# A change to a kernel

A Trainium2 kernel in Tile for eight cores. Each change is traced through the code before it is run; then its result is given, and at the end why.

## The inputs

From the reference program:

~~~python
D_MODEL = 1024
BATCH = 1
SEQ = 256
DEPTH = 2
PLE_DIM = 256
MIX_WIDTH = D_MODEL
RET_HEAD_DIM = 128
RET_HEADS = (MIX_WIDTH // 2) // RET_HEAD_DIM
RET_WIDTH = RET_HEADS * RET_HEAD_DIM
MOBA_HEAD_DIM = 128
MOBA_HEADS = (MIX_WIDTH - RET_WIDTH) // MOBA_HEAD_DIM
MOBA_WIDTH = MOBA_HEADS * MOBA_HEAD_DIM
SPLIT_SIZES = [RET_WIDTH] * 4 + [MOBA_WIDTH] * 4
IN_WIDTH = sum(SPLIT_SIZES)
RET_CHUNK = 128
MOBA_BLOCK = 256
MOBA_TOPK = 3
MOBA_Q_CHUNK = 64
N_BUCKETS = 32
MAX_DISTANCE = 2048
ROPE_THETA = 10000.0
EPS = 1e-6
NEG_INF = -1e30
kernel_name = "hymba_retention_moba_hybrid"
_drawn_inputs = setup_float32
def setup_float32(seed: int = 0) -> dict:
    key = jax.random.key(0)
    ks = jax.random.split(key, 12)
    f = jnp.float32
    nrm = jax.random.normal
    return {
        "x": nrm(ks[0], (BATCH, SEQ, D_MODEL), f),
        "p": nrm(ks[1], (DEPTH, BATCH, SEQ, PLE_DIM), f),
        "norm_g": 1.0 + 0.02 * nrm(ks[2], (DEPTH, D_MODEL), f),
        "w_in": nrm(ks[3], (DEPTH, D_MODEL, IN_WIDTH), f) * D_MODEL ** -0.5,
        "ret_norm_g": 1.0 + 0.02 * nrm(ks[4], (DEPTH, RET_WIDTH), f),
        "q_norm_g": 1.0 + 0.02 * nrm(ks[5], (DEPTH, MOBA_HEAD_DIM), f),
        "k_norm_g": 1.0 + 0.02 * nrm(ks[6], (DEPTH, MOBA_HEAD_DIM), f),
        "rel_bias": 0.5 * nrm(ks[7], (N_BUCKETS, MOBA_HEADS), f),
        "w_out": nrm(ks[8], (DEPTH, MIX_WIDTH, D_MODEL), f) * MIX_WIDTH ** -0.5,
        "w_ple": nrm(ks[9], (DEPTH, PLE_DIM, D_MODEL), f) * PLE_DIM ** -0.5,
        "ple_norm_g": 1.0 + 0.02 * nrm(ks[10], (DEPTH, D_MODEL), f),
        "w_ple_gate": nrm(ks[11], (DEPTH, D_MODEL, D_MODEL), f) * D_MODEL ** -0.5,
    }
def setup_float32(seed=0):
    import zlib
    import numpy as np
    out = dict(_drawn_inputs(seed))
    spreads = {}
    factors = {'ret_norm_g': 5.927,
     'q_norm_g': 8.0,
     'k_norm_g': 8.0,
     'ple_norm_g': 4.621,
     'rel_bias': 5.015}
    for name, (base, spread) in spreads.items():
        noise = np.random.default_rng([zlib.crc32(name.encode()), seed]).standard_normal(out[name].shape)
        drawn = base * np.exp(spread * noise) if base else spread * noise
        out[name] = __import__('jax').numpy.asarray(drawn.astype(out[name].dtype))
    for name, factor in factors.items():
        out[name] = (out[name] * factor).astype(out[name].dtype)
    return out
def setup_inputs():
    return {k: jnp.asarray(v).astype(jnp.bfloat16) for k, v in setup_float32(0).items()}
~~~

## The kernel

This version passes the check below. Parts that the changes do not touch are left out, as marked.

~~~python
import contextlib
import math
import ml_dtypes
import numpy as np
import concourse.bass as bass
from concourse import mybir
BF = mybir.dt.bfloat16
F32 = mybir.dt.float32
I32 = mybir.dt.int32
AF = mybir.ActivationFunctionType
OP = mybir.AluOpType
GROUPS = [list(range(8))]
EPS = 1e-6
S = 256
ALL = ("core_a", "core_b", "hbm")
DM = 1024
def input_shard_spec():
    return {
        "w_in": (None, None, "core_a"),
        "rel_bias": (None, ("core_b", "hbm")),
        "ret_norm_g": (None, ("core_b", "hbm")),
        "w_out": (None, None, ALL),
        "w_ple_gate": (None, None, ALL),
        "w_ple": (None, None, ALL),
        "ple_norm_g": (None, ALL),
    }
NCOL = 24
F_TAB = NCOL + 256 + 256
# ... lines 29 to 31 left out
    half = 64
# ... lines 33 to 70 left out
def bucket_onehot():
    oh = np.zeros((33, 384), np.float32)
    for k in range(384):
        dist = 255 - k
        if dist < 0:
            oh[32, k] = 1.0
        elif dist < 16:
            oh[dist, k] = 1.0
        else:
            v = np.float32(np.log(np.float32(dist) / np.float32(16))) / np.float32(math.log(2048 / 16)) * np.float32(16)
            oh[min(31, 16 + int(v)), k] = 1.0
    return oh
LAT = {
# ... lines 84 to 89 left out
class Plan:
    def __init__(self, nbanks=7):
        self.ops, self.lastw, self.readers = [], {}, {}
        self.nbanks = nbanks
    def add(self, eng, cost, reads, writes, fn, q=0.0, net=False, bias=0.0, gate=False):
        r, w = reads.split(), writes.split()
        if eng == "P":
            cost = 0.03 + cost * 0.62
        preds = set()
        for n in r + w:
            if n in self.lastw:
                preds.add(self.lastw[n])
        for n in w:
            preds.update(self.readers.get(n, ()))
        i = len(self.ops)
        for n in w:
            self.lastw[n] = i
            self.readers[n] = []
        for n in r:
            if n not in w:
                self.readers.setdefault(n, []).append(i)
        self.ops.append(dict(eng=eng, cost=cost, preds=preds, fn=fn, q=q, net=net, bias=bias, gate=gate,
                             banks=[n for n in dict.fromkeys(r + w) if n[0] == "#"]))
    def run(self, banks):
# ... lines 114 to 119 left out
        def tail(o):
            if not o["q"]:
                return o["cost"]
            return o["cost"] + o["q"] + (0.6 if o["net"] else 1.6)
        prio = [0.0] * n
        for i in reversed(range(n)):
            o = ops[i]
            best = 0.0
            for s_ in succ[i]:
                best = max(best, prio[s_] + (0.0 if o["q"] else LAT.get((o["eng"], ops[s_]["eng"]), 0.0)))
            prio[i] = best + tail(o) + o["bias"]
        uses = {}
        for i, o in enumerate(ops):
            for b in o["banks"]:
                uses[b] = uses.get(b, 0) + 1
        free = [(0.0, k) for k in range(self.nbanks)]
        held, lastuse = {}, {}
        npred = [len(o["preds"]) for o in ops]
        ready = [i for i in range(n) if npred[i] == 0]
        done = [0.0] * n
        fin = [0.0] * n
        te, qfree, order = {}, 0.0, []
        start = [0.0] * n
        def est(i):
            o = ops[i]
            t = te.get(o["eng"], T0[o["eng"]])
            for p in o["preds"]:
                if o["gate"] and ops[p]["net"]:
                    t = max(t, start[p] + ops[p]["cost"])
                    continue
                t = max(t, done[p] + (0.0 if ops[p]["q"] else LAT.get((ops[p]["eng"], o["eng"]), 0.0)))
            need = [b for b in o["banks"] if b not in held]
            if need:
                if len(need) > len(free):
                    return None
                t = max(t, sorted(free)[len(need) - 1][0] + 0.1)
            return t
        while ready:
            cand = [(e, i) for e, i in ((est(i), i) for i in ready) if e is not None]
            assert cand, "no PSUM bank free"
            e0, i0 = min(cand, key=lambda c: (c[0], -prio[c[1]]))
# ... lines 161 to 170 left out
            start[i] = e
            if eng == "P" and e < 5.0:
                o["cost"] = (o["cost"] - 0.03) / 0.62
            te[eng] = e + o["cost"]
            if o["q"]:
                qs = max(qfree, te[eng] + (0.45 if o["net"] else 0.65))
                qfree = qs + o["q"]
                done[i] = qfree + (0.15 if o["net"] else 0.96)
            else:
                done[i] = te[eng]
            for b in o["banks"]:
                if uses[b] == 0:
                    free.append((te[eng], held.pop(b)))
# ... lines 184 to 218 left out
def kernel(tc, ins, outs):
# ... lines 220 to 226 left out
    rope_d = nc.inline_tensor(np.ascontiguousarray(tabs[:, :, NCOL + 256:]).reshape(8 * 128, 256), name="core_rope")
# ... lines 228 to 230 left out
    with contextlib.ExitStack() as st:
        cp = st.enter_context(tc.sbuf_pool(name="const", bufs=1))
        ps = st.enter_context(tc.psum_pool(name="ps", bufs=1))
        banks = [ps.tile([128, 512], F32, name=f"bank{k}") for k in range(8)]
        def T(shape, dt, name):
            return cp.tile(shape, dt, name=name)
        x_sb = [T([128, DM], BF, f"x_sb{t}") for t in range(2)]
        wqk = [[T([128, 4, 2, 128], BF, f"wqk{l}{h}") for h in range(2)] for l in range(2)]
        wvz = [[T([128, 4, 2, 128], BF, f"wvz{l}{h}") for h in range(2)] for l in range(2)]
        wo = [T([128, 8, 128], BF, f"wo{l}") for l in range(2)]
        wg = [T([128, 8, 128], BF, f"wg{l}") for l in range(2)]
        wpl = T([128, 2, 2, 128], BF, "wpl")
        tab = T([128, NCOL], F32, "tab")
        mask = T([128, 256], BF, "mask")
        rope = T([128, 256], F32, "rope")
        ident = T([128, 128], BF, "ident")
        identf = T([128, 128], F32, "identf")
        oh = T([33, 384], BF, "oh")
        rb = T([33, 1], BF, "rb")
        vrow = T([16, 128], BF, "vrow")
        rows1 = T([1, 512], BF, "rows1")
# ... lines 252 to 255 left out
        ones = T([128, 128], BF, "ones")
        onesf = T([8, 128], F32, "onesf")
# ... lines 258 to 261 left out
        LT = [(l, t) for l in range(2) for t in range(2)]
        D = {}
        for l, t in LT:
            D["os", l, t] = T([128, 128], BF, f"os{l}{t}")
            D["oA", l, t] = T([128, 8, 128], BF, f"oA{l}{t}")
            D["x1s", l, t] = T([128, 128], BF, f"x1s{l}{t}")
            D["x1A", l, t] = T([128, 8, 128], BF, f"x1A{l}{t}")
            D["r1s", l, t] = T([1, 128], F32, f"r1s{l}{t}")
            D["r1A", l, t] = T([8, 128], F32, f"r1A{l}{t}")
            D["x2s", l, t] = T([128, 128], BF, f"x2s{l}{t}")
            D["x2A", l, t] = T([128, 8, 128], BF, f"x2A{l}{t}")
            if l == 0:
                D["r2s", l, t] = T([1, 128], F32, f"r2s{l}{t}")
                D["r2A", l, t] = T([8, 128], F32, f"r2A{l}{t}")
        for l in range(2):
            D["prs", l, 0] = T([2, 128], F32, f"prs{l}")
            D["prA", l, 0] = T([16, 128], F32, f"prA{l}")
        outs_ = [d[:] for (n, _, _), d in D.items() if n.endswith("A")]
        cc = st.enter_context(tc.collective(replica_groups=GROUPS, shared_outs=outs_, sems=len(outs_)))
        sems = list(cc.sems)
        st.enter_context(tc.manual_schedule())
        L = Plan()
        add = L.add
        def bf(bank, n):
            return bank[:].bitcast(BF)[:, 0:n]
        def gather(name, l, t, rows=False):
            def fn(B):
                o, i = D[name + "A", l, t], D[name + "s", l, t]
                sem = sems.pop(0)
                n = cc.remote_dma_broadcast_einops(
                    o[:], i[:], remote_sem=sem, repeat="R p f -> S (R p) f" if rows else "R p f -> S p R f")
                cc.wait_inc(sem, n, acquire=[o[:]])
            add("G", 0.06, f"{name}s{l}{t}", f"{name}A{l}{t} sent_{name}{l}{t}", fn, q=0.02 if rows else 0.73, net=True)
        def dma(eng, q, reads, writes, o, i, bias=0.0):
            e = {"S": sp, "A": a, "G": g}[eng]
            add(eng, {"S": 0.38, "A": 0.45, "G": 0.44}[eng], reads, writes, lambda B: e.dma_start(out=o, in_=i), q=q, bias=bias)
        reg = {}
        def get_pid(B):
            reg["pid"] = sp.partition_id()
            reg["hoff"] = (reg["pid"] % 4) * 128
        def ddma(q, writes, o, fi, reads=""):
            add("S", 0.46, "pid " + reads, writes, lambda B: sp.dma_start(out=o, in_=fi()), q=q)
        def load_win(l, dst, nm, j0, h, j):
            src = w_in[l].rearrange("(k q) (j c) -> q k j c", q=128, j=4)
            ddma(0.73, f"{nm}{l}{h}{j}", dst[l][h][:, :, j, :],
                 lambda: src[:, 4 * h:4 * h + 4, j0 + j, bass.ds(reg["hoff"], 128)])
        def load_sq(name, dst, nm, l, h):
            src = ins[name][l].rearrange("(k q) c -> q k c", q=128)
            dma("S", 0.73, "", f"{nm}{l}{h}", dst[l][:, 4 * h:4 * h + 4, :], src[:, 4 * h:4 * h + 4, :])
        def flat(ap):
            return ap.rearrange("l c -> (l c)").unsqueeze(0)
        fillw = T([128, 512], BF, "fillw")
        v.memset(fillw[:], 0.0)
        add("V", 0.05, "", "rb1", lambda B: v.memset(rb[32:33, :], -1e30))
        add("V", 0.14, "", "ones", lambda B: v.memset(ones[:], 1.0))
        add("V", 0.14, "", "onesf", lambda B: v.memset(onesf[:], 1.0))
        add("V", 0.05, "", "warm", lambda B: v.memset(warm[:], 0.0))
        add("G", 0.05, "", "mhalf", lambda B: g.memset(mhalf[:], -0.5))
        dma("A", 0.18, "", "ident", ident[:], id_d[:, :], bias=300.0)
        dma("A", 0.03, "", "vrow", vrow[:], ins["norm_g"][:, :].rearrange("l (k c) -> (l k) c", c=128), bias=250.0)
        dma("A", 0.76, "", "x1", x_sb[1][:], x[0, 128:256, :], bias=200.0)
        add("A", 1.4, "warm", "warm", lambda B: a.activation(warm[:], warm[:], AF.Exp), bias=150.0)
        dma("S", 0.76, "", "x0", x_sb[0][:], x[0, 0:128, :], bias=300.0)
        add("S", 0.95, "", "pid", get_pid, bias=200.0)
        for h in range(2):
            for j in range(2):
                load_win(0, wqk, "wqk", 0, h, j)
        ddma(0.07, "tab", tab[:], lambda: tabs_d[bass.ds(reg["pid"] * 128, 128), :])
        ddma(0.364, "rope", rope[:], lambda: rope_d[bass.ds(reg["pid"] * 128, 128), :])
        dma("G", 0.02, "", "rb0", rb[0:32, :], ins["rel_bias"][:, :], bias=150.0)
        dma("G", 0.07, "", "oh", oh[:], oh_d[:, :], bias=150.0)
        dma("G", 0.01, "", "rows1a", rows1[:].rearrange("o (l h c) -> o l h c", l=2, h=2)[:, :, 0, :], ins["q_norm_g"][:, :].unsqueeze(0), bias=140.0)
        dma("G", 0.01, "", "rows1b", rows1[:].rearrange("o (l h c) -> o l h c", l=2, h=2)[:, :, 1, :], ins["k_norm_g"][:, :].unsqueeze(0), bias=140.0)
        dma("S", 0.01, "", "rows2a", rows2[0:1, 0:256], flat(ins["ret_norm_g"][:, :]))
        dma("S", 0.01, "", "rows2b", rows2[0:1, 256:512], flat(ins["ple_norm_g"][:, :]))
        for h in range(2):
            for j in range(2):
                load_win(0, wvz, "wvz", 2, h, j)
        ddma(0.18, "mask", mask[:], lambda: mask_d[bass.ds(reg["pid"] * 128, 128), :])
        ddma(0.01, "grow", grow[:], lambda: ins["norm_g"][1:2, bass.ds(reg["pid"] * 128, 128)])
        for h in range(2):
            load_sq("w_out", wo, "wo", 0, h)
        ddma(0.364, "xo", xo[:], lambda: x[0].rearrange("(t q) d -> q t d", t=2)[:, :, bass.ds(reg["pid"] * 128, 128)])
        dma("S", 0.18, "", "identf", identf[:], idf_d[:, :])
        for l in range(2):
            dma("S", 0.38, "", f"p{l}", p_sb[:, l], p[l, 0].rearrange("(t q) d -> q t d", t=2))
# ... lines 348 to 352 left out
        add("V", 0.08, "#gT", "gT", lambda B: v.tensor_copy(gT[:], bf(B["#gT"], 16)))
# ... lines 354 to 356 left out
        def emit_xt(t):
            for hf in range(2):
                nm = f"#xt{t}{hf}"
                def tr(B, hf=hf, nm=nm):
                    for k in range(4):
                        c = (4 * hf + k) * 128
                        pe.transpose(bf(B[nm], 512)[:, k * 128:(k + 1) * 128], x_sb[t][:, c:c + 128], ident[:])
                def ev(B, hf=hf, nm=nm):
                    v.tensor_tensor(
                        xT[t][:, 4 * hf:4 * hf + 4, :], bf(B[nm], 512).rearrange("q (k c) -> q k c", k=4),
                        gT[:, 4 * hf:4 * hf + 4].unsqueeze(2).to_broadcast([128, 4, 128]), OP.mult)
# ... lines 368 to 375 left out
        add("V", 0.46, "#bps", "bsb", lambda B: v.tensor_copy(bsb[:], B["#bps"][0:1, 0:384]))
        row = bsb[:]
        skew = bass.AP(tensor=row.tensor, offset=row.offset + 127, ap=[list(row.ap[0]), [-1, 128], [1, 256]])
        dma("S", 0.364, "bsb", "tb", tb[:], skew, bias=20.0)
        Ce = [[T([128, 2, 128], F32, f"ce{l}{t}") for t in range(2)] for l in range(2)]
        gqk1 = T([128, 256], F32, "gqk1")
        add("P", 0.43, "rows1a rows1b ones", "#grp", lambda B: pe.matmul(B["#grp"][:], ones[0:1, :], rows1[:], start=True, stop=True))
        def cs(t, i):
            o = t * 128 + i * 64
            return rope[:, o:o + 64]
        def cosb(t):
            return cs(t, 0).unsqueeze(1).to_broadcast([128, 4, 64])
        def grows(B, l):
            return B["#grp"][:, 256 * l:256 * l + 256]
        for t in range(2):
            add("V", 0.4, "#grp tab rope", f"ce0{t}", lambda B, t=t: v.scalar_tensor_tensor(
                Ce[0][t][:].rearrange("q h (a c) -> q (h a) c", a=2), grows(B, 0).rearrange("q (b c) -> q b c", b=4), f_c,
                cosb(t), OP.mult, OP.add))
        add("A", 0.36, "#grp tab", "gqk1", lambda B: a.activation(gqk1[:], grows(B, 1), AF.Copy, scale=f_c))
        def emit_ce1(t):
            add("G", 0.75, "gqk1 rope", f"ce1{t}", lambda B: g.tensor_tensor(
                Ce[1][t][:].rearrange("q h (a c) -> q (h a) c", a=2), gqk1[:].rearrange("q (b c) -> q b c", b=4), cosb(t), OP.add))
        Gn = T([128, 2, 128], F32, "Gn")
# ... lines 399 to 403 left out
        add("V", 0.45, "#grp2 tab", "Gn", lambda B: v.tensor_scalar(
            Gn[:].rearrange("q l c -> q (l c)"), B["#grp2"][:, 0:256], tab[:, 12:13], tab[:, 7:8], OP.mult, OP.add))
        add("A", 0.27, "#grp2", "plb", lambda B: a.copy(plb[:].rearrange("q l c -> q (l c)"), B["#grp2"][:, 256:512]))
        add("P", 0.06, "grow ident", "#gown", lambda B: pe.transpose(bf(B["#gown"], 1), grow[:], ident[0:1, 0:1]))
        add("V", 0.07, "#gown", "gown", lambda B: v.tensor_copy(gown[:], bf(B["#gown"], 1)))
# ... lines 409 to 412 left out
        rpl = T([128, 4], F32, "rpl")
        def ple(l, go):
            for t in range(2):
                nm, pp = f"#pt{l}{t}", f"#pp{l}{t}"
                def tr(B, t=t, nm=nm):
                    for k in range(2):
                        pe.transpose(bf(B[nm], 256)[:, k * 128:(k + 1) * 128], p_sb[:, l, t, k * 128:(k + 1) * 128], ident[:])
                def mm(B, t=t, pp=pp):
                    for k in range(2):
                        pe.matmul(B[pp][:, 0:128], pT[:, l, k, t * 128:(t + 1) * 128], wpl[:, l, k, :], start=(k == 0), stop=(k == 1))
                add("P", 0.21, f"p{l} ident {go}", nm, tr)
                add("A", 0.26, nm, f"pT{l}{t}", lambda B, t=t, nm=nm: a.copy(
                    pT[:, l, :, t * 128:(t + 1) * 128], bf(B[nm], 256).rearrange("q (k c) -> q k c", k=2)))
                add("P", 0.21, f"pT{l}{t} wpl{l}", pp, mm)
                add("A", 0.26, pp, f"pss{l}{t}", lambda B, t=t, pp=pp: a.activation(
                    jp[:], B[pp][:, 0:128], AF.Square, accum_out=pss[:, 2 * l + t:2 * l + t + 1]))
                add("V", 0.2, f"{pp} plb", f"e05{l}{t}", lambda B, t=t, pp=pp: v.tensor_tensor(
                    e05[l][t][:], B[pp][:, 0:128], plb[:, l, :], OP.mult))
            prn, rtn = f"#prp{l}", f"#rt{l}"
            add("P", 0.1, f"pss{l}0 pss{l}1 identf", prn, lambda B: pe.transpose(B[prn][0:2, 0:128], pss[:, 2 * l:2 * l + 2], identf[:]))
            add("V", 0.2, prn, f"prs{l}0", lambda B: v.tensor_copy(D["prs", l, 0][:], B[prn][0:2, 0:128]))
            gather("pr", l, 0, rows=True)
            add("P", 0.06, f"prA{l}0 tab", rtn, lambda B: pe.matmul(B[rtn][:, 0:2], D["prA", l, 0][:], tab[0:16, 16:18], start=True, stop=True))
            add("V", 0.07, rtn, f"wr{l}", lambda B: v.tensor_scalar(wr[:, 2 * l:2 * l + 2], B[rtn][:, 0:2], 4.0 / DM, 4.0 * EPS, OP.mult, OP.add))
            add("G", 0.66, f"wr{l} mhalf", f"rpl{l}", lambda B: g.tensor_tensor(
                rpl[:, 2 * l:2 * l + 2], wr[:, 2 * l:2 * l + 2], mhalf[:, 0:2], OP.pow))
            for t in range(2):
                c = 2 * l + t
                add("V", 0.2, f"rpl{l}", f"e05{l}{t}", lambda B, t=t, c=c: v.tensor_scalar(
                    e05[l][t][:], e05[l][t][:], rpl[:, c:c + 1], None, OP.mult))
        qkT = [T([128, 2, 256], BF, f"qkT{l}") for l in range(2)]
        vb = {(l, t): T([128, 128], BF, f"vb{l}{t}") for l, t in LT}
        def attention(l, t):
            s_ = f"{l}{t}"
            def TT(shape, dt, name):
                return T(shape, dt, name + s_)
            src = xT[t] if l == 0 else D["x2A", 0, t]
            def srcn(h):
                return f"xT{t}{h}" if l == 0 else f"x2A0{t}"
            qpn, vzn = "#qp" + s_, "#vz" + s_
            def proj(h, wt, nm):
                def fn(B):
                    for k in range(4 * h, 4 * h + 4):
                        pe.matmul(B[nm][:, 0:256], src[:, k, :], wt[l][h][:, k % 4].rearrange("q j c -> q (j c)"),
                                  start=(k == 0), stop=(k == 7))
                return fn
            for h in range(2):
                add("P", 0.85, f"{srcn(h)} wqk{l}{h}0 wqk{l}{h}1", qpn, proj(h, wqk, qpn))
            w, r, wB = TT([128, 1], F32, "w"), TT([128, 1], F32, "r"), TT([128, 2], F32, "wB")
            if l == 0:
                ssn = f"ssx{t}"
            else:
                ssn = "#sst" + s_
                add("P", 0.06, f"r2A0{t} onesf", ssn, lambda B: pe.matmul(
                    B[ssn][:, 0:1], D["r2A", 0, t][:], onesf[:, 0:1], start=True, stop=True))
            def wfn(B):
                ss = ssx[:, t:t + 1] if l == 0 else B[ssn][:, 0:1]
                v.tensor_scalar(w[:], ss, 4.0 / DM, 4.0 * EPS, OP.mult, OP.add)
            add("V", 0.07, ssn, "w" + s_, wfn)
            add("V", 0.13, f"w{s_} tab", "wB" + s_, lambda B: v.tensor_scalar(wB[:], tab[:, 2 * t:2 * t + 2], w[:], None, OP.mult))
            add("G", 0.505, f"w{s_} mhalf", "r" + s_, lambda B: g.tensor_tensor(r[:], w[:], mhalf[:, 0:1], OP.pow))
            ssqk, jk, sqk = TT([128, 2], F32, "ssqk"), TT([128, 128], BF, "jk"), TT([128, 2], F32, "sqk")
            for h in range(2):
                add("A", 0.26, qpn, f"ssqk{s_}{h}", lambda B, h=h: a.activation(
                    jk[:], B[qpn][:, h * 128:(h + 1) * 128], AF.Square, accum_out=ssqk[:, h:h + 1]))
            add("V", 0.13, f"ssqk{s_}0 ssqk{s_}1 wB{s_} tab", f"arg{s_}", lambda B: v.scalar_tensor_tensor(
                ssqk[:], ssqk[:], tab[:, 6:7], wB[:], OP.mult, OP.add))
            add("G", 0.66, f"arg{s_} mhalf", f"sqk{s_}0 sqk{s_}1", lambda B: g.tensor_tensor(sqk[:], ssqk[:], mhalf[:, 0:2], OP.pow))
            ra, rbt = TT([128, 256], F32, "ra"), TT([128, 2, 2, 64], F32, "rbt")
            sn = cs(t, 1).unsqueeze(1).to_broadcast([128, 2, 64])
            def qv(B):
                return B[qpn][:, 0:256].rearrange("p (a h c) -> p a h c", a=2, h=2)
            add("V", 0.335, f"{qpn} ce{s_}", "ra" + s_, lambda B: v.tensor_tensor(
                ra[:], B[qpn][:, 0:256], Ce[l][t][:].rearrange("q h c -> q (h c)"), OP.mult))
            add("V", 0.2, f"{qpn} rope", f"rbt{s_}0", lambda B: v.scalar_tensor_tensor(
                rbt[:, :, 0, :], qv(B)[:, :, 1, :], -1.0, sn, OP.mult, OP.mult))
            add("V", 0.2, f"{qpn} rope", f"rbt{s_}1", lambda B: v.tensor_tensor(rbt[:, :, 1, :], qv(B)[:, :, 0, :], sn, OP.mult))
            qkr, junk = TT([128, 256], BF, "qkr"), TT([128, 2], F32, "junk")
            tpn = "#tqk" + s_
            for h in range(2):
                add("V", 0.27, f"ra{s_} rbt{s_}0 rbt{s_}1 sqk{s_}{h}", f"qkr{s_}{h}", lambda B, h=h: v.tensor_tensor_reduce(
                    qkr[:, h * 128:(h + 1) * 128], ra[:, h * 128:(h + 1) * 128],
                    rbt[:, h].rearrange("p a c -> p (a c)"), sqk[:, h:h + 1], 0.0, OP.add, OP.add, junk[:, h:h + 1]))
                add("P", 0.1, f"qkr{s_}{h} ident", tpn, lambda B, h=h: pe.transpose(
                    bf(B[tpn], 256)[:, h * 128:(h + 1) * 128], qkr[:, h * 128:(h + 1) * 128], ident[:]))
            kq = qkT[l]
            add("A", 0.26, tpn, "kq" + s_, lambda B: a.copy(
# ... lines 500 to 506 left out
            add("V", 0.13 + 0.135 * (t + 1), f"{sn_} tb tab", "ns" + s_, lambda B: v.tensor_tensor_reduce(
                ns[:, 0:n], B[sn_][:, 0:n], tb[:, 256 - n:256], -1.0, tab[:, 13:14], OP.add, OP.min, nmx[:]))
            def rmm(B):
                for kb in range(t + 1):
                    pe.matmul(B[rn][:, kb * 128:(kb + 1) * 128], kq[:, 1, kb * 128:(kb + 1) * 128],
                              kq[:, 0, t * 128:(t + 1) * 128], start=True, stop=True)
            add("P", 0.11 * (t + 1), kqs, rn, rmm)
            RT, E, rs = TT([128, 256], BF, "RT"), TT([128, 256], BF, "E"), TT([128, 1], F32, "rs")
            add("A", 0.28 + 0.107 * (t + 1), "ns" + s_, f"E{s_} rs{s_}", lambda B: a.activation(
                E[:, 0:n], ns[:, 0:n], AF.Exp, scale=-1.0, bias=nmx[:], accum_out=rs[:]))
            add("V", 0.065 + 0.135 * (t + 1), f"{rn} mask", "RT" + s_, lambda B: v.tensor_tensor(
                RT[:, 0:n], B[rn][:, 0:n], mask[:, 256 - n:256], OP.mult))
            for h in range(2):
                add("P", 0.85, f"{srcn(h)} wvz{l}{h}0 wvz{l}{h}1", vzn, proj(h, wvz, vzn))
            vs, sv, nm, th = TT([128, 128], F32, "vs"), TT([128, 1], F32, "sv"), TT([128, 1], F32, "nm"), TT([128, 128], F32, "th")
            zr, zg = TT([128, 128], F32, "zr"), TT([128, 128], F32, "zg")
            add("A", 0.35, f"{vzn} r{s_}", "vs" + s_, lambda B: a.activation(vs[:], B[vzn][:, 0:128], AF.Copy, scale=r[:], accum_out=sv[:]))
            add("V", 0.13, f"vs{s_} tab", "nm" + s_, lambda B: v.tensor_scalar(nm[:], sv[:], tab[:, 10:11], None, OP.mult))
            add("A", 0.34, f"{vzn} r{s_} nm{s_}", "vb" + s_, lambda B: a.activation(vb[l, t][:], B[vzn][:, 0:128], AF.Identity, scale=r[:], bias=nm[:]))
            add("A", 0.25, f"{vzn} r{s_}", "th" + s_, lambda B: a.activation(th[:], B[vzn][:, 128:256], AF.Tanh, scale=r[:]))
            add("V", 0.263, f"{vzn} r{s_} Gn", "zr" + s_, lambda B: v.scalar_tensor_tensor(
                zr[:], B[vzn][:, 128:256], r[:], Gn[:, l, :], OP.mult, OP.mult))
            add("V", 0.2, f"th{s_} zr{s_}", "zg" + s_, lambda B: v.scalar_tensor_tensor(zg[:], th[:], 1.0, zr[:], OP.add, OP.mult))
            ten, opn = "#te" + s_, "#op" + s_
            def tre(B):
                for kb in range(t + 1):
                    pe.transpose(bf(B[ten], 256)[:, kb * 128:(kb + 1) * 128], E[:, kb * 128:(kb + 1) * 128], ident[:])
            add("P", 0.11 * (t + 1), f"E{s_} ident", ten, tre)
            ET, t1b = TT([128, 256], BF, "ET"), TT([128, 1], F32, "t1b")
            add("A", 0.14 + 0.107 * (t + 1), f"{ten} tab", "ET" + s_, lambda B: a.activation(ET[:, 0:n], bf(B[ten], 256)[:, 0:n], AF.Copy))
            def t1fn(B):
                v.tensor_scalar(t1b[:], rs[:], rs[:], tab[:, 9:10], OP.mult, OP.add)
            add("V", 0.19, f"rs{s_} tab", "t1b" + s_, t1fn)
            def omm1(B):
                for kb in range(t + 1):
                    pe.matmul(B[opn][:, 0:128], RT[:, kb * 128:(kb + 1) * 128], vb[l, kb][:], start=(kb == 0), stop=False)
            def omm2(B):
                for kb in range(t + 1):
                    pe.matmul(B[opn][:, 0:128], ET[:, kb * 128:(kb + 1) * 128], vb[l, kb][:], start=False, stop=(kb == t))
# ... lines 546 to 550 left out
            add("V", 0.13, f"so{s_} t1b{s_} tab", "ao" + s_, lambda B: v.scalar_tensor_tensor(so_[:], so_[:], tab[:, 8:9], t1b[:], OP.mult, OP.add))
            add("G", 0.5, f"ao{s_} mhalf", "sc" + s_, lambda B: g.tensor_tensor(sc[:], so_[:], mhalf[:, 0:1], OP.pow))
            add("V", 0.263, f"{opn} sc{s_} zg{s_}", "o" + s_, lambda B: v.scalar_tensor_tensor(o[:], B[opn][:, 0:128], sc[:], zg[:], OP.mult, OP.mult))
            ton = "#to" + s_
            add("P", 0.107, f"o{s_} ident", ton, lambda B: pe.transpose(bf(B[ton], 128), o[:], ident[:]))
            add("V", 0.13, ton, "os" + s_, lambda B: v.tensor_copy(D["os", l, t][:], bf(B[ton], 128)))
            gather("o", l, t)
        def tail(l, t):
            s_ = f"{l}{t}"
            def TT(shape, dt, name):
                return T(shape, dt, name + s_)
            oA, xA = D["oA", l, t], D["x1A", l, t]
            xpn, y2n, gpn, r1n = "#xp" + s_, "#y2" + s_, "#gp" + s_, "#r1" + s_
            def chain(nm, lhs, rhs, start, last=True):
                def half(h):
                    def fn(B):
                        for k in range(4 * h, 4 * h + 4):
                            pe.matmul(B[nm][:, 0:128], lhs(k), rhs(k), start=(start and k == 0), stop=(k == 7 and last))
                    return fn
                return half
            yc = chain(xpn, lambda k: wo[l][:, k, :], lambda k: oA[:, k, :], False)
            xqn = "#xq" + s_
            yc2 = chain(xqn, lambda k: wo[l][:, k, :], lambda k: oA[:, k, :], False, last=False)
            y2c = chain(y2n, lambda k: oA[:, k, :], lambda k: wo[l][:, k, :], False)
            gc = chain(gpn, lambda k: xA[:, k, :], lambda k: wg[l][:, k, :], True)
            if l == 0:
                add("P", 0.107, "xo ident", xpn, lambda B: pe.matmul(B[xpn][:, 0:128], xo[:, t, :], ident[:], start=True, stop=False))
            else:
                add("P", 0.43, f"xres{t} identf", xpn, lambda B: pe.matmul(B[xpn][:, 0:128], identf[:], xres[t][:], start=True, stop=False))
                add("P", 0.43, f"xres{t} identf", y2n, lambda B: pe.matmul(B[y2n][:, 0:128], xres[t][:], identf[:], start=True, stop=False))
            for h in range(2):
                add("P", 0.43, f"oA{s_} wo{l}{h}", xpn, yc(h))
            add("V", 0.2, xpn, "x1s" + s_, lambda B: v.tensor_copy(D["x1s", l, t][:], B[xpn][:, 0:128]))
            gather("x1", l, t)
            sq = TT([128, 128], BF, "sq")
            add("A", 0.17, xpn, "sq" + s_, lambda B: a.activation(sq[:], B[xpn][:, 0:128], AF.Square))
            add("P", 0.107, f"sq{s_} ones", f"{r1n} go{s_}", lambda B: pe.matmul(B[r1n][0:1, 0:128], ones[:, 0:1], sq[:], start=True, stop=True))
            add("V", 0.2, r1n, "r1s" + s_, lambda B: v.tensor_copy(D["r1s", l, t][:], B[r1n][0:1, 0:128]))
            gather("r1", l, t, rows=True)
            if l:
                for h in range(2):
                    add("P", 0.43, f"oA{s_} wo{l}{h} go{s_}", y2n, y2c(h))
            else:
                add("P", 0.107, f"xo ident go{s_}", xqn, lambda B: pe.matmul(B[xqn][:, 0:128], xo[:, t, :], ident[:], start=True, stop=False))
                for h in range(2):
                    add("P", 0.43, f"oA{s_} wo{l}{h}", xqn, yc2(h))
            for h in range(2):
                add("P", 0.43, f"x1A{s_} wg{l}{h}", gpn, gc(h))
            w1, r1, tg = TT([128, 1], F32, "w1"), TT([128, 1], F32, "r1"), TT([128, 128], F32, "tg")
            rbn = "#rb" + s_
            add("P", 0.06, f"r1A{s_} onesf", rbn, lambda B: pe.matmul(B[rbn][:, 0:1], D["r1A", l, t][:], onesf[:, 0:1], start=True, stop=True))
            add("V", 0.07, rbn, "w1" + s_, lambda B: v.tensor_scalar(w1[:], B[rbn][:, 0:1], 4.0 / DM, 4.0 * EPS, OP.mult, OP.add))
            add("G", 0.505, f"w1{s_} mhalf", "r1" + s_, lambda B: g.tensor_tensor(r1[:], w1[:], mhalf[:, 0:1], OP.pow))
            add("A", 0.25, f"{gpn} r1{s_}", "tg" + s_, lambda B: a.activation(tg[:], B[gpn][:, 0:128], AF.Tanh, scale=r1[:]))
            x2s = D["x2s", l, t]
            u = TT([128, 128], BF if l == 0 else F32, "u")
            add("V", 0.2, f"tg{s_} e05{s_}", "u" + s_, lambda B: v.scalar_tensor_tensor(u[:], tg[:], 1.0, e05[l][t][:], OP.add, OP.mult))
            if l == 0:
                add("P", 0.107, f"u{s_} ident", xqn, lambda B: pe.matmul(B[xqn][:, 0:128], u[:], ident[:], start=False, stop=True))
                add("V", 0.26, f"{xqn} gown", "x2s" + s_, lambda B: v.tensor_scalar(x2s[:], B[xqn][:, 0:128], gown[:], None, OP.mult))
# ... lines 611 to 613 left out
                add("A", 0.17, xqn, "sq2" + s_, lambda B: a.activation(sq2[:], B[xqn][:, 0:128], AF.Square))
                add("P", 0.107, f"sq2{s_} ones", r2n, lambda B: pe.matmul(B[r2n][0:1, 0:128], ones[:, 0:1], sq2[:], start=True, stop=True))
                add("V", 0.2, r2n, "r2s" + s_, lambda B: v.tensor_copy(D["r2s", l, t][:], B[r2n][0:1, 0:128]))
                gather("r2", l, t, rows=True)
                add("A", 0.17, xqn, f"xres{t}", lambda B: a.copy(xres[t][:], B[xqn][:, 0:128]))
            else:
                add("V", 0.2, f"u{s_} {y2n}", "x2s" + s_, lambda B: v.tensor_tensor(x2s[:], u[:], B[y2n][:, 0:128], OP.add))
                gather("x2", l, t)
                dma("S", 0.76, "x2A" + s_, "out" + s_, out[0, t * 128:(t + 1) * 128, :], D["x2A", l, t][:].rearrange("q r f -> q (r f)"))
        attention(0, 0)
        attention(0, 1)
        ple(0, "")
        tail(0, 0)
        tail(0, 1)
        o_sent, r_sent, x_sent = "sent_o00 sent_o01", "sent_r100 sent_r101", "sent_x200 sent_x201"
        HJ = [(h, j) for h in range(2) for j in range(2)]
        def gated(after, dst, nm, load):
            add("G", 0.06, after, nm, lambda B: g.memset(dst, 0.0), gate=True, bias=50.0)
            load()
        for h, j in HJ:
            load_win(1, wqk, "wqk", 0, h, j)
        for n_, (h, j) in enumerate(HJ):
            gated(o_sent if n_ == 0 else r_sent, wvz[1][h][0:1, 0, j, 0:1], f"wvz1{h}{j}", lambda: load_win(1, wvz, "wvz", 2, h, j))
        for nm, name, dst in (("wo", "w_out", wo), ("wg", "w_ple_gate", wg)):
# ... lines 638 to 650 left out
~~~

## The check

Each version is built for the chip and then run in the instruction-level simulator with its race detector on. The run must end, and the outputs must be finite and agree with the reference within bounds. A version can fail by a data race, a semaphore race, a deadlock, NaN or inf, wrong values, a read of memory that it has not written, or a refusal by the build. The simulator fills memory that was never written with NaN and refuses most reads of bytes that still belong to an earlier tile. Tile gives a tile its slot at its first write; tiles of one tag take their slots in the order in which the code first writes them, while other ready work may be reordered; a deadlock over slots is found when the kernel is built. The race detector takes semaphore waits and drains, with what follows from them, as order. Queue order serves between TensorE's matmuls and transposes, except in the row-tile case below; on another engine it does not order a compute instruction's write after an earlier compute instruction's read, whatever the distance. It also counts as data races, when nothing orders them, two engines on one PSUM bank and 32-partition quadrant, reads included; two matmuls from different row tiles of one tiling mode into one bank and quadrant; and two Pool instructions in which different Q7 cores both read or both write the same 16 partitions, the cores being counted from each operand's start partition. A wait on an engine's compute instruction covers its earlier compute instructions. Most reads of SBUF or PSUM bytes last written under another tensor's name are refused, padding included.

## Change 1, to the kernel above

~~~diff
--- before.py
+++ after.py
@@ -134,6 +134,7 @@
                 uses[b] = uses.get(b, 0) + 1
         free = [(0.0, k) for k in range(self.nbanks)]
         held, lastuse = {}, {}
+        turn = {}
         npred = [len(o["preds"]) for o in ops]
         ready = [i for i in range(n) if npred[i] == 0]
         done = [0.0] * n
@@ -148,6 +149,10 @@
                     t = max(t, start[p] + ops[p]["cost"])
                     continue
                 t = max(t, done[p] + (0.0 if ops[p]["q"] else LAT.get((ops[p]["eng"], o["eng"]), 0.0)))
+            for b in o["banks"]:
+                for e2, t2 in turn.get(b, {}).items():
+                    if e2 != o["eng"] and o["eng"] != "P":
+                        t = max(t, t2 + LAT.get((e2, o["eng"]), 0.0))
             need = [b for b in o["banks"] if b not in held]
             if need:
                 if len(need) > len(free):
@@ -172,6 +177,9 @@
             if eng == "P" and e < 5.0:
                 o["cost"] = (o["cost"] - 0.03) / 0.62
             te[eng] = e + o["cost"]
+            if eng != "P":
+                for b in o["banks"]:
+                    turn.setdefault(b, {})[eng] = te[eng]
             if o["q"]:
                 qs = max(qfree, te[eng] + (0.45 if o["net"] else 0.65))
                 qfree = qs + o["q"]
@@ -242,7 +250,8 @@
         wpl = T([128, 2, 2, 128], BF, "wpl")
         tab = T([128, NCOL], F32, "tab")
         mask = T([128, 256], BF, "mask")
-        rope = T([128, 256], F32, "rope")
+        rope = T([128, 384], F32, "rope")
+        one8 = T([128, 8], F32, "one8")
         ident = T([128, 128], BF, "ident")
         identf = T([128, 128], F32, "identf")
         oh = T([33, 384], BF, "oh")
@@ -264,10 +273,8 @@
         for l, t in LT:
             D["os", l, t] = T([128, 128], BF, f"os{l}{t}")
             D["oA", l, t] = T([128, 8, 128], BF, f"oA{l}{t}")
-            D["x1s", l, t] = T([128, 128], BF, f"x1s{l}{t}")
-            D["x1A", l, t] = T([128, 8, 128], BF, f"x1A{l}{t}")
-            D["r1s", l, t] = T([1, 128], F32, f"r1s{l}{t}")
-            D["r1A", l, t] = T([8, 128], F32, f"r1A{l}{t}")
+            D["x1s", l, t] = T([128, 65], F32, f"x1s{l}{t}")
+            D["x1A", l, t] = T([128, 8, 65], F32, f"x1A{l}{t}")
             D["x2s", l, t] = T([128, 128], BF, f"x2s{l}{t}")
             D["x2A", l, t] = T([128, 8, 128], BF, f"x2A{l}{t}")
             if l == 0:
@@ -277,21 +284,25 @@
             D["prs", l, 0] = T([2, 128], F32, f"prs{l}")
             D["prA", l, 0] = T([16, 128], F32, f"prA{l}")
         outs_ = [d[:] for (n, _, _), d in D.items() if n.endswith("A")]
-        cc = st.enter_context(tc.collective(replica_groups=GROUPS, shared_outs=outs_, sems=len(outs_)))
+        cc = st.enter_context(tc.collective(replica_groups=GROUPS, shared_outs=outs_, sems=len(outs_) + 1))
         sems = list(cc.sems)
         st.enter_context(tc.manual_schedule())
         L = Plan()
         add = L.add
         def bf(bank, n):
             return bank[:].bitcast(BF)[:, 0:n]
-        def gather(name, l, t, rows=False):
+        def gather(name, l, t, rows=False, more="", half=None):
+            lo, hi, hn = (0, 128, "") if half is None else (64 * half, 64 * half + 64, "ab"[half])
             def fn(B):
                 o, i = D[name + "A", l, t], D[name + "s", l, t]
+                if half is not None:
+                    o, i = o[lo:hi], i[lo:hi]
                 sem = sems.pop(0)
                 n = cc.remote_dma_broadcast_einops(
                     o[:], i[:], remote_sem=sem, repeat="R p f -> S (R p) f" if rows else "R p f -> S p R f")
                 cc.wait_inc(sem, n, acquire=[o[:]])
-            add("G", 0.06, f"{name}s{l}{t}", f"{name}A{l}{t} sent_{name}{l}{t}", fn, q=0.02 if rows else 0.73, net=True)
+            add("G", 0.06, f"{name}s{l}{t} {more}", f"{name}A{l}{t}{hn} sent_{name}{l}{t}{hn}", fn,
+                q=0.02 if rows else 0.73 * (hi - lo) / 128, net=True)
         def dma(eng, q, reads, writes, o, i, bias=0.0):
             e = {"S": sp, "A": a, "G": g}[eng]
             add(eng, {"S": 0.38, "A": 0.45, "G": 0.44}[eng], reads, writes, lambda B: e.dma_start(out=o, in_=i), q=q, bias=bias)
@@ -316,6 +327,7 @@
         add("V", 0.14, "", "ones", lambda B: v.memset(ones[:], 1.0))
         add("V", 0.14, "", "onesf", lambda B: v.memset(onesf[:], 1.0))
         add("V", 0.05, "", "warm", lambda B: v.memset(warm[:], 0.0))
+        add("V", 0.07, "", "one8", lambda B: v.memset(one8[:], 1.0))
         add("G", 0.05, "", "mhalf", lambda B: g.memset(mhalf[:], -0.5))
         dma("A", 0.18, "", "ident", ident[:], id_d[:, :], bias=300.0)
         dma("A", 0.03, "", "vrow", vrow[:], ins["norm_g"][:, :].rearrange("l (k c) -> (l k) c", c=128), bias=250.0)
@@ -323,19 +335,19 @@
         add("A", 1.4, "warm", "warm", lambda B: a.activation(warm[:], warm[:], AF.Exp), bias=150.0)
         dma("S", 0.76, "", "x0", x_sb[0][:], x[0, 0:128, :], bias=300.0)
         add("S", 0.95, "", "pid", get_pid, bias=200.0)
-        for h in range(2):
-            for j in range(2):
+        for j in range(2):
+            for h in range(2):
                 load_win(0, wqk, "wqk", 0, h, j)
         ddma(0.07, "tab", tab[:], lambda: tabs_d[bass.ds(reg["pid"] * 128, 128), :])
-        ddma(0.364, "rope", rope[:], lambda: rope_d[bass.ds(reg["pid"] * 128, 128), :])
+        ddma(0.364, "rope", rope[:, 0:256], lambda: rope_d[bass.ds(reg["pid"] * 128, 128), :])
         dma("G", 0.02, "", "rb0", rb[0:32, :], ins["rel_bias"][:, :], bias=150.0)
         dma("G", 0.07, "", "oh", oh[:], oh_d[:, :], bias=150.0)
         dma("G", 0.01, "", "rows1a", rows1[:].rearrange("o (l h c) -> o l h c", l=2, h=2)[:, :, 0, :], ins["q_norm_g"][:, :].unsqueeze(0), bias=140.0)
         dma("G", 0.01, "", "rows1b", rows1[:].rearrange("o (l h c) -> o l h c", l=2, h=2)[:, :, 1, :], ins["k_norm_g"][:, :].unsqueeze(0), bias=140.0)
         dma("S", 0.01, "", "rows2a", rows2[0:1, 0:256], flat(ins["ret_norm_g"][:, :]))
         dma("S", 0.01, "", "rows2b", rows2[0:1, 256:512], flat(ins["ple_norm_g"][:, :]))
-        for h in range(2):
-            for j in range(2):
+        for j in range(2):
+            for h in range(2):
                 load_win(0, wvz, "wvz", 2, h, j)
         ddma(0.18, "mask", mask[:], lambda: mask_d[bass.ds(reg["pid"] * 128, 128), :])
         ddma(0.01, "grow", grow[:], lambda: ins["norm_g"][1:2, bass.ds(reg["pid"] * 128, 128)])
@@ -383,6 +395,11 @@
         def cs(t, i):
             o = t * 128 + i * 64
             return rope[:, o:o + 64]
+        add("G", 0.4, "rope", "nsin", lambda B: g.tensor_scalar(
+            rope[:, 256:384].rearrange("q (t c) -> q t c", t=2), rope[:, 0:256].rearrange("q (t a c) -> q t a c", t=2, a=2)[:, :, 1, :],
+            -1.0, None, OP.mult))
+        def pair(ap, step):
+            return bass.AP(tensor=ap.tensor, offset=ap.offset, ap=[list(ap.ap[0]), [step, 2], [1, 64]])
         def cosb(t):
             return cs(t, 0).unsqueeze(1).to_broadcast([128, 4, 64])
         def grows(B, l):
@@ -449,15 +466,15 @@
             src = xT[t] if l == 0 else D["x2A", 0, t]
             def srcn(h):
                 return f"xT{t}{h}" if l == 0 else f"x2A0{t}"
-            qpn, vzn = "#qp" + s_, "#vz" + s_
-            def proj(h, wt, nm):
+            qkn, vn, zn = ["#q" + s_, "#k" + s_], "#v" + s_, "#z" + s_
+            def proj(h, j, wt, nm):
                 def fn(B):
                     for k in range(4 * h, 4 * h + 4):
-                        pe.matmul(B[nm][:, 0:256], src[:, k, :], wt[l][h][:, k % 4].rearrange("q j c -> q (j c)"),
-                                  start=(k == 0), stop=(k == 7))
+                        pe.matmul(B[nm][:, 0:128], src[:, k, :], wt[l][h][:, k % 4, j, :], start=(k == 0), stop=(k == 7))
                 return fn
-            for h in range(2):
-                add("P", 0.85, f"{srcn(h)} wqk{l}{h}0 wqk{l}{h}1", qpn, proj(h, wqk, qpn))
+            for j in range(2):
+                for h in range(2):
+                    add("P", 0.43, f"{srcn(h)} wqk{l}{h}{j}", qkn[j], proj(h, j, wqk, qkn[j]))
             w, r, wB = TT([128, 1], F32, "w"), TT([128, 1], F32, "r"), TT([128, 2], F32, "wB")
             if l == 0:
                 ssn = f"ssx{t}"
@@ -473,24 +490,21 @@
             add("G", 0.505, f"w{s_} mhalf", "r" + s_, lambda B: g.tensor_tensor(r[:], w[:], mhalf[:, 0:1], OP.pow))
             ssqk, jk, sqk = TT([128, 2], F32, "ssqk"), TT([128, 128], BF, "jk"), TT([128, 2], F32, "sqk")
             for h in range(2):
-                add("A", 0.26, qpn, f"ssqk{s_}{h}", lambda B, h=h: a.activation(
-                    jk[:], B[qpn][:, h * 128:(h + 1) * 128], AF.Square, accum_out=ssqk[:, h:h + 1]))
+                add("A", 0.26, qkn[h], f"ssqk{s_}{h}", lambda B, h=h: a.activation(
+                    jk[:], B[qkn[h]][:, 0:128], AF.Square, accum_out=ssqk[:, h:h + 1]))
             add("V", 0.13, f"ssqk{s_}0 ssqk{s_}1 wB{s_} tab", f"arg{s_}", lambda B: v.scalar_tensor_tensor(
                 ssqk[:], ssqk[:], tab[:, 6:7], wB[:], OP.mult, OP.add))
             add("G", 0.66, f"arg{s_} mhalf", f"sqk{s_}0 sqk{s_}1", lambda B: g.tensor_tensor(sqk[:], ssqk[:], mhalf[:, 0:2], OP.pow))
             ra, rbt = TT([128, 256], F32, "ra"), TT([128, 2, 2, 64], F32, "rbt")
-            sn = cs(t, 1).unsqueeze(1).to_broadcast([128, 2, 64])
-            def qv(B):
-                return B[qpn][:, 0:256].rearrange("p (a h c) -> p a h c", a=2, h=2)
-            add("V", 0.335, f"{qpn} ce{s_}", "ra" + s_, lambda B: v.tensor_tensor(
-                ra[:], B[qpn][:, 0:256], Ce[l][t][:].rearrange("q h c -> q (h c)"), OP.mult))
-            add("V", 0.2, f"{qpn} rope", f"rbt{s_}0", lambda B: v.scalar_tensor_tensor(
-                rbt[:, :, 0, :], qv(B)[:, :, 1, :], -1.0, sn, OP.mult, OP.mult))
-            add("V", 0.2, f"{qpn} rope", f"rbt{s_}1", lambda B: v.tensor_tensor(rbt[:, :, 1, :], qv(B)[:, :, 0, :], sn, OP.mult))
+            for h in range(2):
+                add("V", 0.2, f"{qkn[h]} ce{s_}", f"ra{s_}{h}", lambda B, h=h: v.tensor_tensor(
+                    ra[:, h * 128:(h + 1) * 128], B[qkn[h]][:, 0:128], Ce[l][t][:, h, :], OP.mult))
+                add("V", 0.2, f"{qkn[h]} nsin", f"rbt{s_}{h}", lambda B, h=h: v.tensor_tensor(
+                    rbt[:, h], pair(B[qkn[h]][:, 64:128], -64), pair(rope[:, 256 + 64 * t:320 + 64 * t], 64 * t - 192), OP.mult))
             qkr, junk = TT([128, 256], BF, "qkr"), TT([128, 2], F32, "junk")
             tpn = "#tqk" + s_
             for h in range(2):
-                add("V", 0.27, f"ra{s_} rbt{s_}0 rbt{s_}1 sqk{s_}{h}", f"qkr{s_}{h}", lambda B, h=h: v.tensor_tensor_reduce(
+                add("V", 0.27, f"ra{s_}{h} rbt{s_}{h} sqk{s_}{h}", f"qkr{s_}{h}", lambda B, h=h: v.tensor_tensor_reduce(
                     qkr[:, h * 128:(h + 1) * 128], ra[:, h * 128:(h + 1) * 128],
                     rbt[:, h].rearrange("p a c -> p (a c)"), sqk[:, h:h + 1], 0.0, OP.add, OP.add, junk[:, h:h + 1]))
                 add("P", 0.1, f"qkr{s_}{h} ident", tpn, lambda B, h=h: pe.transpose(
@@ -516,16 +530,17 @@
                 E[:, 0:n], ns[:, 0:n], AF.Exp, scale=-1.0, bias=nmx[:], accum_out=rs[:]))
             add("V", 0.065 + 0.135 * (t + 1), f"{rn} mask", "RT" + s_, lambda B: v.tensor_tensor(
                 RT[:, 0:n], B[rn][:, 0:n], mask[:, 256 - n:256], OP.mult))
-            for h in range(2):
-                add("P", 0.85, f"{srcn(h)} wvz{l}{h}0 wvz{l}{h}1", vzn, proj(h, wvz, vzn))
+            for j, nm in enumerate((vn, zn)):
+                for h in range(2):
+                    add("P", 0.43, f"{srcn(h)} wvz{l}{h}{j}", nm, proj(h, j, wvz, nm))
             vs, sv, nm, th = TT([128, 128], F32, "vs"), TT([128, 1], F32, "sv"), TT([128, 1], F32, "nm"), TT([128, 128], F32, "th")
             zr, zg = TT([128, 128], F32, "zr"), TT([128, 128], F32, "zg")
-            add("A", 0.35, f"{vzn} r{s_}", "vs" + s_, lambda B: a.activation(vs[:], B[vzn][:, 0:128], AF.Copy, scale=r[:], accum_out=sv[:]))
+            add("A", 0.35, f"{vn} r{s_}", "vs" + s_, lambda B: a.activation(vs[:], B[vn][:, 0:128], AF.Copy, scale=r[:], accum_out=sv[:]))
             add("V", 0.13, f"vs{s_} tab", "nm" + s_, lambda B: v.tensor_scalar(nm[:], sv[:], tab[:, 10:11], None, OP.mult))
-            add("A", 0.34, f"{vzn} r{s_} nm{s_}", "vb" + s_, lambda B: a.activation(vb[l, t][:], B[vzn][:, 0:128], AF.Identity, scale=r[:], bias=nm[:]))
-            add("A", 0.25, f"{vzn} r{s_}", "th" + s_, lambda B: a.activation(th[:], B[vzn][:, 128:256], AF.Tanh, scale=r[:]))
-            add("V", 0.263, f"{vzn} r{s_} Gn", "zr" + s_, lambda B: v.scalar_tensor_tensor(
-                zr[:], B[vzn][:, 128:256], r[:], Gn[:, l, :], OP.mult, OP.mult))
+            add("A", 0.34, f"{vn} r{s_} nm{s_}", "vb" + s_, lambda B: a.activation(vb[l, t][:], B[vn][:, 0:128], AF.Identity, scale=r[:], bias=nm[:]))
+            add("A", 0.25, f"{zn} r{s_}", "th" + s_, lambda B: a.activation(th[:], B[zn][:, 0:128], AF.Tanh, scale=r[:]))
+            add("V", 0.263, f"{zn} r{s_} Gn", "zr" + s_, lambda B: v.scalar_tensor_tensor(
+                zr[:], B[zn][:, 0:128], r[:], Gn[:, l, :], OP.mult, OP.mult))
             add("V", 0.2, f"th{s_} zr{s_}", "zg" + s_, lambda B: v.scalar_tensor_tensor(zg[:], th[:], 1.0, zr[:], OP.add, OP.mult))
             ten, opn = "#te" + s_, "#op" + s_
             def tre(B):
@@ -559,7 +574,8 @@
             s_ = f"{l}{t}"
             def TT(shape, dt, name):
                 return T(shape, dt, name + s_)
-            oA, xA = D["oA", l, t], D["x1A", l, t]
+            oA, x1A = D["oA", l, t], D["x1A", l, t]
+            xA = x1A[:].bitcast(BF)
             xpn, y2n, gpn, r1n = "#xp" + s_, "#y2" + s_, "#gp" + s_, "#r1" + s_
             def chain(nm, lhs, rhs, start, last=True):
                 def half(h):
@@ -572,7 +588,7 @@
             xqn = "#xq" + s_
             yc2 = chain(xqn, lambda k: wo[l][:, k, :], lambda k: oA[:, k, :], False, last=False)
             y2c = chain(y2n, lambda k: oA[:, k, :], lambda k: wo[l][:, k, :], False)
-            gc = chain(gpn, lambda k: xA[:, k, :], lambda k: wg[l][:, k, :], True)
+            gc = chain(gpn, lambda k: xA[:, k, 0:128], lambda k: wg[l][:, k, :], True)
             if l == 0:
                 add("P", 0.107, "xo ident", xpn, lambda B: pe.matmul(B[xpn][:, 0:128], xo[:, t, :], ident[:], start=True, stop=False))
             else:
@@ -580,13 +596,13 @@
                 add("P", 0.43, f"xres{t} identf", y2n, lambda B: pe.matmul(B[y2n][:, 0:128], xres[t][:], identf[:], start=True, stop=False))
             for h in range(2):
                 add("P", 0.43, f"oA{s_} wo{l}{h}", xpn, yc(h))
-            add("V", 0.2, xpn, "x1s" + s_, lambda B: v.tensor_copy(D["x1s", l, t][:], B[xpn][:, 0:128]))
-            gather("x1", l, t)
+            x1s = D["x1s", l, t]
             sq = TT([128, 128], BF, "sq")
             add("A", 0.17, xpn, "sq" + s_, lambda B: a.activation(sq[:], B[xpn][:, 0:128], AF.Square))
-            add("P", 0.107, f"sq{s_} ones", f"{r1n} go{s_}", lambda B: pe.matmul(B[r1n][0:1, 0:128], ones[:, 0:1], sq[:], start=True, stop=True))
-            add("V", 0.2, r1n, "r1s" + s_, lambda B: v.tensor_copy(D["r1s", l, t][:], B[r1n][0:1, 0:128]))
-            gather("r1", l, t, rows=True)
+            add("V", 0.2, xpn, "x1s" + s_, lambda B: v.tensor_copy(x1s[:].bitcast(BF)[:, 0:128], B[xpn][:, 0:128]))
+            add("P", 0.107, f"sq{s_} ones", f"{r1n} go{s_}", lambda B: pe.matmul(B[r1n][:, 0:1], sq[:], ones[:, 0:1], start=True, stop=True))
+            add("V", 0.07, r1n, "x1t" + s_, lambda B: v.tensor_copy(x1s[:, 64:65], B[r1n][:, 0:1]))
+            gather("x1", l, t, more="x1t" + s_)
             if l:
                 for h in range(2):
                     add("P", 0.43, f"oA{s_} wo{l}{h} go{s_}", y2n, y2c(h))
@@ -597,9 +613,9 @@
             for h in range(2):
                 add("P", 0.43, f"x1A{s_} wg{l}{h}", gpn, gc(h))
             w1, r1, tg = TT([128, 1], F32, "w1"), TT([128, 1], F32, "r1"), TT([128, 128], F32, "tg")
-            rbn = "#rb" + s_
-            add("P", 0.06, f"r1A{s_} onesf", rbn, lambda B: pe.matmul(B[rbn][:, 0:1], D["r1A", l, t][:], onesf[:, 0:1], start=True, stop=True))
-            add("V", 0.07, rbn, "w1" + s_, lambda B: v.tensor_scalar(w1[:], B[rbn][:, 0:1], 4.0 / DM, 4.0 * EPS, OP.mult, OP.add))
+            j8 = TT([128, 8], F32, "j8")
+            add("V", 0.08, f"x1A{s_} one8", "w1" + s_, lambda B: v.tensor_tensor_reduce(
+                j8[:], x1A[:, :, 64], one8[:], 4.0 / DM, 4.0 * EPS, OP.mult, OP.add, w1[:]))
             add("G", 0.505, f"w1{s_} mhalf", "r1" + s_, lambda B: g.tensor_tensor(r1[:], w1[:], mhalf[:, 0:1], OP.pow))
             add("A", 0.25, f"{gpn} r1{s_}", "tg" + s_, lambda B: a.activation(tg[:], B[gpn][:, 0:128], AF.Tanh, scale=r1[:]))
             x2s = D["x2s", l, t]
@@ -618,15 +634,18 @@
                 add("A", 0.17, xqn, f"xres{t}", lambda B: a.copy(xres[t][:], B[xqn][:, 0:128]))
             else:
                 add("V", 0.2, f"u{s_} {y2n}", "x2s" + s_, lambda B: v.tensor_tensor(x2s[:], u[:], B[y2n][:, 0:128], OP.add))
-                gather("x2", l, t)
-                dma("S", 0.76, "x2A" + s_, "out" + s_, out[0, t * 128:(t + 1) * 128, :], D["x2A", l, t][:].rearrange("q r f -> q (r f)"))
+                for hf in range(2) if t else (None,):
+                    gather("x2", l, t, half=hf)
+                    lo, hi, hn = (0, 128, "") if hf is None else (64 * hf, 64 * hf + 64, "ab"[hf])
+                    dma("S", 0.76 * (hi - lo) / 128, "x2A" + s_ + hn, "out" + s_ + hn, out[0, t * 128 + lo:t * 128 + hi, :],
+                        D["x2A", l, t][lo:hi].rearrange("q r f -> q (r f)"))
         attention(0, 0)
         attention(0, 1)
         ple(0, "")
         tail(0, 0)
         tail(0, 1)
-        o_sent, r_sent, x_sent = "sent_o00 sent_o01", "sent_r100 sent_r101", "sent_x200 sent_x201"
-        HJ = [(h, j) for h in range(2) for j in range(2)]
+        o_sent, r_sent, x_sent = "sent_o00 sent_o01", "sent_x100 sent_x101", "sent_x200 sent_x201"
+        HJ = [(h, j) for j in range(2) for h in range(2)]
         def gated(after, dst, nm, load):
             add("G", 0.06, after, nm, lambda B: g.memset(dst, 0.0), gate=True, bias=50.0)
             load()
~~~

### Trace

1. The hunks in order.
   - `run`: adds `turn`, which delays a non-P op on a bank behind another non-P engine's last op there.
   - `rope` grows to [128,384]; `one8` [128,8] F32 is new.
   - `x1s`/`x1A` become F32 with 65 columns; `r1s`/`r1A` go. `sems=len(outs_)+1`.
   - `gather` gains `more` and `half`.
   - Loads are reordered j before h; `rope[:, 0:256]` is the DMA target.
   - `nsin` on Pool fills rope[256:384]; `pair` builds an AP.
   - Attention: `#qp` splits into `#q`,`#k`; `#vz` into `#v`,`#z`; `rbt` takes one op per h.
   - Tail: row sums travel in column 64; `w1` comes from a reduce; the last x2 gather and output DMA are halved.
   - `r_sent` names x1; `HJ` is reordered.

2. `turn`. Only `est` reads it, to raise `t`; it removes no predecessor. Banks still pass through `held`, `free` and `uses`. It moves time estimates, and an op's dependencies are untouched.

3. Semaphores. Do the pops match the supply? The "A" tiles are o 4, x1 4, x2 4, r2 2, pr 2, so 16, and the list holds 17. Gathers are o 4, x1 4, x2 2 in layer 0, x2 1+2 in layer 1, r2 2, pr 2: 17. Each gather takes its own semaphore by `sems.pop(0)` and waits on it for the returned `n`, so no two gathers share a semaphore.

4. Halved gather. For t=1, hf=0, `o[0:64]` and `i[0:64]` are sent, then 64:128. The names are `x2A11a` and `x2A11b`; each output DMA reads its own name and writes rows 128..191 or 192..255 of `out`. `acquire=[o[:]]` is the slice, since `o` was rebound. Both halves read `x2s11` after its only writer. Layer 0 and t=0 keep the empty suffix, so `x2A0{t}` in `srcn` and `sent_x200` still resolve.

5. `nsin`. Input: rope[0:256] viewed as t,a,c with a=1, columns 64..127 and 192..255. Output: 256..319 and 320..383. No overlap. It reads the name "rope", written by the DMA, and is SBUF to SBUF on Pool. The consumers read "nsin", which follows "rope", so both column ranges exist first.

6. `pair` on rope. t=0: offset 256, step -192, so columns 256..319 (−sin) then 64..127 (sin). t=1: offset 320, step -128, so 320..383 then 192..255, which is cs(1,1). On the bank: offset 64, step -64, so 64..127 then 0..63. Thus `rbt[:,h,0]` = upper half × −sin and `rbt[:,h,1]` = lower half × sin, as the two removed ops gave. Partitions stay in dim 0 and later dims stay in the row. One input is PSUM and one SBUF, which respects the one-PSUM-tensor limit the Trainium skill gives for VectorE under PSUM. `skew` already uses a hand-built AP with a negative step over a tile.

7. Projections. `proj(h, j, ...)` sets start at k=0 and stop at k=7, with h=0 before h=1 on the same bank name. Could a start clear another open group's bits? The Trainium skill's PSUM page says `first_mm` clears the whole bank on the quadrants written; q, k, v and z hold different banks while live, so their groups are apart. Weights `wt[l][h][:, k % 4, j, :]` are [128,128], and the op names `wqk{l}{h}{j}`, the tile loaded by that j.

8. Readers. `ssqk` h uses `qkn[h]`; `ra` h and `rbt` h write separate halves, and `qkr` h reads just those. `th` and `zr` read columns 0:128 of `#z`, matching the shrunk product. ScalarE and VectorE both read `#q`; that pair on one bank must be ordered. Tile serialises two engines on one bank of a tensor, and the banks are tiles, so it holds.

9. Bank supply. Could the planner reach `assert cand, "no PSUM bank free"` with four projections per tile instead of two, over 7 banks? In layer 1, `#xp1t` and `#y21t` may be opened early by `xres`, holding 4 and leaving 3. `#q` and `#k` are freed by `ssqk`, `ra` and `rbt`, which need no further bank once `ce` and `nsin` exist. `#v` and `#z` need `r`, which needs `#sst`, a single small matmul on r2A. A block would require `#v10`, `#z10` and `#v11` all opened before `#sst10`. r2A00 is gathered soon after x2A00, and x2A01 only later, with greedy choice by earliest time. The choice lines of `run` are partly left out, so this is not excluded by print, but no line makes it happen.

10. x1 packing. `x1s` is 65 F32 words, 130 BF elements; the first copy writes BF 0..127 (words 0..63), the second word 64. All 260 bytes are written before the gather, which reads both `x1s` and `x1t` names. `xA[:, k, 0:128]` takes the bf16 part of slot k; word 64 starts on a 4-byte boundary.

11. Row sum. `#xp` is [feature, token]. The new matmul `sq[:]` as lhsT with `ones[:, 0:1]` gives [token,1], so partition p of word 64 holds token p's partial for this core. After the gather `x1A[p, R, 64]` has eight partials. The reduce computes (x·1)·4/DM, sums over 8 and starts at 4·EPS: the argument order follows `qkr` (scale, initial, op0, op1, accumulator). Result: the former `w1`. `one8` is memset by V and named as a read.

12. Removed waits. `r1A` and `#rb` vanish with their only printed readers; `w1` now names `x1A`. `r_sent` names `sent_x100 sent_x101`, which `gather` writes, and those are net ops, so `gate` still applies. The renamed `#qp`/`#vz` are not seen in any printed later line; lines 500-506, 546-550 and 638-650 are left out.

13. Space. Added per partition: 512 bytes of rope, small `one8` and `j8`, a few bytes per x1 tile, less `r1s` and `r1A`. Growth is small.

14. Weighing. No certain fault was found. The riskiest new access is the word-64 read of `x1A`, closed by the gather reading both `x1s` and `x1t`; the riskiest planning point is bank demand in step 9, possible but unforced. The forecast is a pass, with residual doubt on the planner's bank assertion.

Verdict before the run: it passes the check (chance of passing: 77 in 100).

### Result

The version passed the check.

## Why change 1 passed

A near version produced NaN or inf:

~~~text
concourse.bass_interp.WorkerFailure: Worker process crashed during simulation: 2 (exit code 1), 6 (exit code 1), 7 (exit code 1), 8 (exit code 1)
Worker 2 raised bass_rust.NonfiniteError: x1s01_151 has 1 nan elements, 0.006009615384615385%
(The other workers' errors are in this exception's `raised`, and on stderr.)
~~~

From that version to this one (the hunks that bear on the fault; one other is left out):

~~~diff
--- before.py
+++ after.py
@@ -274,6 +274,6 @@
             D["os", l, t] = T([128, 128], BF, f"os{l}{t}")
             D["oA", l, t] = T([128, 8, 128], BF, f"oA{l}{t}")
-            D["x1s", l, t] = T([128, 130], BF, f"x1s{l}{t}")
-            D["x1A", l, t] = T([128, 8, 130], BF, f"x1A{l}{t}")
+            D["x1s", l, t] = T([128, 65], F32, f"x1s{l}{t}")
+            D["x1A", l, t] = T([128, 8, 65], F32, f"x1A{l}{t}")
             D["x2s", l, t] = T([128, 128], BF, f"x2s{l}{t}")
             D["x2A", l, t] = T([128, 8, 128], BF, f"x2A{l}{t}")
@@ -575,5 +575,6 @@
             def TT(shape, dt, name):
                 return T(shape, dt, name + s_)
-            oA, xA = D["oA", l, t], D["x1A", l, t]
+            oA, x1A = D["oA", l, t], D["x1A", l, t]
+            xA = x1A[:].bitcast(BF)
             xpn, y2n, gpn, r1n = "#xp" + s_, "#y2" + s_, "#gp" + s_, "#r1" + s_
             def chain(nm, lhs, rhs, start, last=True):
@@ -599,7 +600,7 @@
             sq = TT([128, 128], BF, "sq")
             add("A", 0.17, xpn, "sq" + s_, lambda B: a.activation(sq[:], B[xpn][:, 0:128], AF.Square))
-            add("V", 0.2, xpn, "x1s" + s_, lambda B: v.tensor_copy(x1s[:, 0:128], B[xpn][:, 0:128]))
+            add("V", 0.2, xpn, "x1s" + s_, lambda B: v.tensor_copy(x1s[:].bitcast(BF)[:, 0:128], B[xpn][:, 0:128]))
             add("P", 0.107, f"sq{s_} ones", f"{r1n} go{s_}", lambda B: pe.matmul(B[r1n][:, 0:1], sq[:], ones[:, 0:1], start=True, stop=True))
-            add("V", 0.07, r1n, "x1t" + s_, lambda B: v.tensor_copy(x1s[:, 128:130].bitcast(F32), B[r1n][:, 0:1]))
+            add("V", 0.07, r1n, "x1t" + s_, lambda B: v.tensor_copy(x1s[:, 64:65], B[r1n][:, 0:1]))
             gather("x1", l, t, more="x1t" + s_)
             if l:
@@ -615,5 +616,5 @@
             j8 = TT([128, 8], F32, "j8")
             add("V", 0.08, f"x1A{s_} one8", "w1" + s_, lambda B: v.tensor_tensor_reduce(
-                j8[:], xA[:, :, 128:130].bitcast(F32).rearrange("q r o -> q (r o)"), one8[:], 4.0 / DM, 4.0 * EPS, OP.mult, OP.add, w1[:]))
+                j8[:], x1A[:, :, 64], one8[:], 4.0 / DM, 4.0 * EPS, OP.mult, OP.add, w1[:]))
             add("G", 0.505, f"w1{s_} mhalf", "r1" + s_, lambda B: g.tensor_tensor(r1[:], w1[:], mhalf[:, 0:1], OP.pow))
             add("A", 0.25, f"{gpn} r1{s_}", "tg" + s_, lambda B: a.activation(tg[:], B[gpn][:, 0:128], AF.Tanh, scale=r1[:]))
~~~

The delicate place is the packed `x1s` tile, which carries 128 bf16 values and one fp32 row sum. In the near version it was declared `T([128, 130], BF, ...)` and the sum was written through `x1s[:, 128:130].bitcast(F32)`.

The message reports one NaN, 0.006009615384615385% of `x1s01`. That is 1 of 128 × 130 = 16640, so the count was taken in the declared bf16. The likely element is the low half of a finite fp32 sum: those 16 bits are arbitrary mantissa bits, and an all-ones bf16 exponent field with a nonzero fraction reads as NaN. The message does not name the column.

This version declares `T([128, 65], F32, ...)`, writes the sum natively to `x1s[:, 64:65]`, and puts the bf16 values in through `x1s[:].bitcast(BF)[:, 0:128]`. A pair of bf16 values read as one fp32 word is non-finite only if its upper bf16 has an all-ones exponent, which finite values never have. `x1A` follows the same declaration, with `xA` as its bf16 view and `x1A[:, :, 64]` as the sums.

The deciding rule is that finiteness is judged in the dtype of the view through which an operand is read; the gather reads `i[:]` with no bitcast, so here that is the tile's declared dtype, which agrees with the message's count. The near version's arithmetic uses the same bytes; on a chip it was not run.

The trace in hindsight. Step 10 decided the layout: 65 words, 260 bytes, all written before the gather. It closed the data flow and alignment, but never asked how the simulator's finiteness check would read a mixed tile, the risk the near run exposes.

Step 13 is false at "Growth is small": unpadded, 816 bytes are added (512 rope, 32 `one8`, 128 `j8`, 144 x1 tiles) and 4096 removed (eight 512-byte r1 tiles), a shrink of 3280.

Step 8 rested on a guess that Tile's bank serialisation holds under `manual_schedule()`. Step 9 rested partly on left-out lines of `run`, and its sentence that a block would require `#v10`, `#z10` and `#v11` is too narrow: `#z11` in place of `#v11` would fill the three remaining banks as well. Step 3's 17 gathers assume the left-out calls for layer 1 and the `x2` gather of layer 0, which is not printed either. Its words that each gather "waits on it" are false: `cc.wait_inc` here only declares the count, and this core's later accesses of the acquired buffer wait for it. The pass settles these doubts for the build and the simulator only.

To carry over. When a change packs fp32 and bf16 into one tile, check what each part's bytes look like in the dtype of every view that reads them: here an fp32 value read by the gather through a bf16 view could read as NaN, while finite bf16 pairs read through an fp32 view could not.
